# A change to a kernel

A Trainium2 kernel in raw Bass. Each change is traced through the code before it is run; then its result is given, and at the end why.

## The inputs

From the reference program:

~~~python
D_MODEL = 2048
BATCH = 1
SEQ = 256
DEPTH = 2
EPS = 1e-6
NEG = -1e30
QB = 128
MLA_HEADS = 8
MLA_Q_RANK = 384
MLA_KV_RANK = 128
MLA_NOPE = 64
MLA_ROPE = 32
MLA_V = 64
MLA_QK = MLA_NOPE + MLA_ROPE
ROPE_THETA = 10000.0
DIL_HEADS = 12
DIL_HD = 64
DIL_W = DIL_HEADS * DIL_HD
DIL_PATTERNS = ((128, 1), (512, 4), (2048, 16))
N_BUCKETS = 32
BUCKET_MAX_DIST = 1024
ML_HEADS = 4
ML_HD = 192
ML_W = ML_HEADS * ML_HD
ML_CONV = 5
ML_CHUNK = 128
ML_F_BIAS_LO = 3.0
ML_F_BIAS_HI = 6.0
N_GROUPS = 4
EXPERTS_PER_GROUP = 4
N_EXPERTS = N_GROUPS * EXPERTS_PER_GROUP
MOE_TOPK = 2
D_EXPERT = 512
IN_SIZES = (MLA_Q_RANK, MLA_KV_RANK, MLA_ROPE, DIL_W, DIL_W, DIL_W, ML_W, ML_W, ML_W, 4 * ML_HEADS)
C_IN = sum(IN_SIZES)
D_MIX = MLA_HEADS * MLA_V + DIL_W + ML_W
kernel_name = 'hybrid_mla_dilated_mlstm_hmoe_encoder'
~~~

The reference program's inputs, by name, type and shape:

~~~text
x: float32 [1, 256, 2048]
positions: int32 [1, 256]
rel_bias: float32 [32, 12]
norm_mix: float32 [2, 2048]
w_in: float32 [2, 2048, 5168]
mla_norm_cq: float32 [2, 384]
mla_w_uq: float32 [2, 384, 768]
mla_norm_ckv: float32 [2, 128]
mla_w_ukv: float32 [2, 128, 1024]
mla_q_norm: float32 [2, 96]
mla_k_norm: float32 [2, 96]
dil_q_norm: float32 [2, 64]
dil_k_norm: float32 [2, 64]
ml_conv_w: float32 [2, 5, 768]
ml_conv_b: float32 [2, 768]
ml_w_q: float32 [2, 4, 192, 192]
ml_w_k: float32 [2, 4, 192, 192]
ml_gate_bias: float32 [2, 2, 2, 4]
ml_out_norm: float32 [2, 768]
w_out: float32 [2, 2048, 2048]
norm_ffn: float32 [2, 2048]
router_group_w: float32 [2, 2048, 4]
router_group_b: float32 [2, 4]
router_expert_w: float32 [2, 2048, 16]
router_expert_b: float32 [2, 16]
moe_w_gate: float32 [2, 16, 2048, 512]
moe_w_up: float32 [2, 16, 2048, 512]
moe_w_down: float32 [2, 16, 512, 2048]
~~~

## The kernel

This version passes the check below. Parts that the changes do not touch are left out, as marked.

~~~python
from contextlib import ExitStack
import numpy as np
import concourse.bass as bass
from concourse import mybir
F32 = mybir.dt.float32
I32 = mybir.dt.int32
ALU = mybir.AluOpType
ACT = mybir.ActivationFunctionType
AX = mybir.AxisListType.X
P = 128
S = 256
NT = S // P
D = 2048
KT = D // P
DEPTH = 2
EPS = 1e-6
NEG = -1e30
H_A, QR, KVR, NOPE, ROPE, DV_A = 8, 384, 128, 64, 32, 64
# ... lines 19 to 21 left out
H_D, HD_D = 12, 64
# ... lines 23 to 25 left out
H_M, HD_M, TAPS = 4, 192, 5
W_M = H_M * HD_M
CB = HD_M // 2
NCB = W_M // CB
NG, EPG, F_E = 4, 4, 512
# ... lines 31 to 37 left out
MG = KR + ROPE
DQ = MG + 4 * H_M
# ... lines 40 to 44 left out
C_PR = MO + W_M
CH = 256
SLOT = KT * CH
NSLOT = 6
N_MAIN = (C_IN - D_DQ - 4 * H_M) // CH
N_SEQ = N_MAIN - W_M // CH
N_UB = W_M // P
UC = 2 * N_UB * HD_M
K_A = KT - W_M // P
TILES = SLOT // CH
N_OUT = D // CH
# ... lines 56 to 70 left out
MLSTM_AT = {1 + 2 * h: h for h in range(H_M + 1)}
H_TOP = HD_M - P
MIX_AT = 14
PRODUCTS = ("p1", "p6", "c11", "w", "p5", "c21", "c12")
STEP_AFTER = {"p6": 0, "w": 1, "p5": 2, "c12": 3}
DILATED_AFTER = {(5, "p6"): 20, (5, "w"): 21, (5, "c21"): 22, (6, "p1"): 23, (6, "c11"): 24, (6, "p5"): 25, (6, "c12"): 26}
N_PAIR = N_SEQ // 2
HK = KT // 2
# ... lines 79 to 85 left out
GROUPS = 4
def t5_buckets(rel):
    half = N_BUCKETS // 2
# ... lines 89 to 111 left out
class Uses:
    def __init__(self, n):
        self.n, self.at = n, {}
        self.count = {"pre": [0] * n, "layer": [0] * n}
        self.part = "pre"
    def once(self, name, r):
        c = self.count[self.part]
        self.at[name] = (self.part, r, c[r])
        c[r] += 1
    def where(self, name):
        return self.at[name][1]
    def before(self, name, l=0):
        part, r, k = self.at[name]
        if part == "pre":
            return k
# ... lines 127 to 132 stand in the diff
    b.part = "layer"
    for j in range(3):
        b.once(f"c{j}", 4 + j)
# ... lines 136 to 146 left out
    for u in range(N_PAIR):
        for name in PRODUCTS:
            b.once(f"{name}_{u}", (u + (name in ("p6", "w", "c21"))) % 2)
            at = step_of(u, name)
            if at is not None:
                if at == 3:
                    b.once("gcols", 2)
                plan_step(b, at)
    for j in range(2 * N_PAIR, N_SEQ):
        b.once(f"m{j}", N_PAIR % 2)
# ... lines 157 to 167 stand in the diff
                if h in (0, 2):
                    for j2 in range(2):
                        b.once(f"ms{h + j2}", ((5, 4), (2, 3))[h // 2][j2])
                if h == 1:
# ... lines 172 to 178 stand in the diff
        b.once(f"ob{j}", j % 2)
    b.once("route", 5)
    b.once("ss2", 6)
# ... lines 182 to 213 left out
    if at in MLA_AT:
# ... lines 215 to 229 left out
def plan_queries_keys(b, g):
    for n, c in enumerate("abc"):
        b.once(f"mq{c}{g}", 2 + n)
    if g == 0:
        b.once("w0", 6)
        b.once("w1", 7)
# ... lines 236 to 242 stand in the diff
AFTER_SUMS = "A1"
def plan_slots():
    r = Uses(NSLOT + 3)
    r.part = "layer"
    order, held = [5, 0, 1, 2, 3, 4], set()
    latest = {}
    for name in FRONT:
# ... lines 250 to 262 left out
    rank = {n: i for i, n in enumerate(FRONT)}
    rank["mw"] = rank["A1"] + 0.5
    experts = [IN_BIAS] + sorted(range(NSLOT), key=lambda n: rank[latest[n]]) + [IN_XN, IN_PR]
    for j, name in enumerate(EXPERT):
        r.once(name, experts[j % len(experts)])
    return r
BANKS, SLOTS = plan_banks(), plan_slots()
# ... lines 270 to 276 stand in the diff
LAST_READER.update({f"dn{half}{j}_{i}": f"dy{2 * half + 1}_{i}" for half in range(2) for j in range(2) for i in range(NE // 2)})
class Steps:
    def __init__(self, eng, sem):
        self.eng, self.sem, self.n = eng, sem, 0
    def did(self, ins):
        ins.then_inc(self.sem, 1)
        self.n += 1
    def wait(self):
        self.eng.wait_ge(self.sem, self.n)
def build(nc, a, consts, onehot, lncount, out):
    with ExitStack() as ctx:
# ... lines 288 to 292 left out
        X = sb("X", [P, KT, S])
        XN = sb("XN", [P, KT, S])
        PR = sb("PR", [P, NT, C_PR])
# ... lines 296 to 337 left out
        at = KT * S
# ... lines 339 to 360 left out
        w_rt = scr[:, 2560:2560 + KT * P // GROUPS].rearrange("p (k n) -> p k n", k=KT)
# ... lines 362 to 372 left out
        xnf = XN[:, :, :].rearrange("p k s -> p (k s)")
# ... lines 374 to 383 left out
        def y_t(k):
            if k < 4:
                return PR[:, k // 2, k % 2 * S:(k % 2 + 1) * S]
            if k < 10:
                return PR[:, :, DQ + (k - 4) * P:DQ + (k - 3) * P]
            return XN[:, k, :]
# ... lines 390 to 406 left out
        const_in, bias_in, bias_out, pos_in, rw_in, done = map(
            sem, ("const_in", "bias_in", "bias_out", "pos_in", "rw_in", "done"))
# ... lines 409 to 412 left out
        def signal(name):
            return stages[name][0], 1
        def after(name, l, j=0, i=None, stride=0):
            s, n = stages[name]
            return s, l * n + (j + 1) + (0 if i is None else i * stride)
        for name, n in (("sq", 4), ("sq_sum", 1), ("xg_even", KT // 2), ("xg_odd", KT // 2), ("rstd_x", 1), ("xn_n", 1), ("a_sums", 1), ("w_sums", 3 * N_PAIR), ("lat_std", 1), ("lat_n", 1),
                        ("a_roped", 1), ("a_sq", 1), ("a_ss", 1), ("a_std", 1), ("a_n", 1),
# ... lines 420 to 425 stand in the diff
            return ps[:, BANKS.where(name), :]
        def ready(name, l=0):
            return psum_full[BANKS.where(name)], BANKS.before(name, l) + 1
        def freed(name, l=0):
            return psum_free[BANKS.where(name)], BANKS.before(name, l)
        def copied(name, l=0):
            return psum_free[BANKS.where(name)], BANKS.before(name, l) + 1
        def made(name):
            return psum_full[BANKS.where(name)], 1
        def read(name):
            return psum_free[BANKS.where(name)], 1
        def slot(name):
            s = SLOTS.where(name)
            return ring[:, s, :] if s < NSLOT else spare[s]
        def empty(name, l):
# ... lines 441 to 447 left out
            if SLOTS.where(name) == IN_BIAS:
                return copied(f"ds{H_D - 1}", l)
            if SLOTS.where(name) in (IN_XN, IN_PR):
                return ready(f"ob{N_OUT - 1}", l)
            return ready(LAST_READER[before], l - 1) if l else None
        def loaded(name, l):
            s = SLOTS.where(name)
            return slot_full[s], 16 * (SLOTS.before(name, l) + 1)
        a_sum = X[:, :, :].rearrange("p k s -> p (k s)").rearrange("p (n k s) -> p n k s", n=4, k=HK)
# ... lines 457 to 462 stand in the diff
        SWEEP_BLOCKS = [(w, half) for half in range(2) for w in ("moe_w_gate", "moe_w_up")] + [("moe_w_down", half) for half in range(2)]
        def wait_alone(eng, semaphore, value):
# ... lines 465 to 467 left out
        def sweep_due(eng):
            return (eng.value_load(fi[0:1, 1:2], min_val=0, max_val=DEPTH), eng.value_load(fi[0:1, 0:1], min_val=0, max_val=1))
        block = ctx.enter_context(nc.Block())
        @block.sync
        def _(sp):
            sp.dma_start(par[:, :, :], a["params"]).then_inc(par_in, 16)
            def load_x(q):
                sp.dma_start(X[:, 4 * q:4 * q + 4, :], a["x_t"][:, 4 * q:4 * q + 4, :]).then_inc(x_in[q], 16)
            def load(name, l, src, width=SLOT):
                due = empty(name, l)
                if due:
                    sp.wait_ge(*due)
                sp.dma_start(slot(name)[:, 0:width], src).then_inc(slot_full[SLOTS.where(name)], 16)
            for l in range(DEPTH):
                due, half = empty("c0", l), HK * LAT[0][1]
                if due:
                    sp.wait_ge(*due)
# ... lines 485 to 487 left out
                sp.dma_start(slot("c0")[:, 0:half], a["w_lat0"][l][:, 0:half]).then_inc(c0_half, 16)
# ... lines 489 to 491 left out
                sp.dma_start(slot("c0")[:, half:2 * half], a["w_lat0"][l][:, half:2 * half]).then_inc(slot_full[SLOTS.where("c0")], 16)
                for j in (1, 2):
                    load(f"c{j}", l, a["w_lat12"][l, j - 1], width=KT * LAT[j][1])
                load("up", l, a["w_up"][l], width=3 * W_D + 1024)
                for j in range(W_M // CH):
                    load(f"mu{j}", l, a["w_main"][l, 3 * W_D // CH + j])
                load("mw", l, a["w_mqk"][l], width=UC)
                for j in range(3 * W_D // CH):
# ... lines 500 to 507 stand in the diff
                    load(f"B{j}", l, a["w_out_b"][l, j])
                for i in range(NE // 2):
                    for half in range(2):
                        for n, w in (("g", "moe_w_gate"), ("u", "moe_w_up")):
                            for j in range(2):
                                load(f"{n}{half}{j}_{i}", l, a[w][l, 2 * i + j, half])
                    for half in range(2):
                        for j in range(2):
                            load(f"dn{half}{j}_{i}", l, a["moe_w_down"][l, 2 * i + j, half])
                def half_of(w, e, half):
                    return a[w][l, :, half].rearrange("e p c -> e (p c)")[bass.ds(e, 1), :].rearrange("e (p c) -> (e p) c", p=P)
                wait_alone(sp, *after("flags", l))
                runs, due = sweep_due(sp)
                with sp.If(due > 0):
                    with sp.Fori(0, NE) as e:
                        sp.wait_ge(sweep_dve, runs * SWEEP_DVE + 4 + e * 2)
                        for n, (w, half) in enumerate(SWEEP_BLOCKS):
                            sp.dma_start(ring[:, n, :], half_of(w, e, half)).then_inc(sweep_load, 16)
                    wait_alone(sp, sweep_dve, runs * SWEEP_DVE + SWEEP_DVE)
            for q in range(4):
                for k in range(2):
                    sp.wait_ge(*copied(f"sc{2 * q + k}_{NE // 2 - 1}", DEPTH - 1))
                sp.dma_start(out[:, 4 * q:4 * q + 4, :], X[:, 4 * q:4 * q + 4, :]).then_inc(done, 16)
            sp.wait_ge(done, 16 * 4)
        @block.gpsimd
        def _(pool):
# ... lines 534 to 542 left out
            pool.dma_start(BIAS[:, :, :], bass.AP(bias_dram.tensor, 0, [[1, P], [2 * S, H_D], [1, S + P]])).then_inc(bias_out, 16)
            pool.wait_ge(bias_out, 32)
            for l in range(DEPTH):
                if l:
                    for k in range(KT // 2):
                        pool.wait_ge(*copied(f"sc{k}_{NE // 2 - 1}", l - 1))
                    pool.dma_start(x_dram, X[:, :, :]).then_inc(x_out, 16)
                    last = [n for n in EXPERT if SLOTS.where(n) == IN_BIAS][-1]
                    pool.wait_ge(*ready(LAST_READER[last], l - 1))
                    pool.wait_ge(*ready("mu0", l))
                    pool.dma_start(BIAS[:, :, :], bass.AP(bias_dram.tensor, 0, [[1, P], [2 * S, H_D], [1, S + P]])).then_inc(bias_out, 16)
# ... lines 554 to 556 left out
                pool.dma_start(X[:, :, :], x_dram if l else a["x_t"]).then_inc(x_back, 16)
            pool.wait_ge(x_back, 16 * DEPTH)
            pool.wait_ge(bias_out, 32 + 16 * (DEPTH - 1))
        @block.tensor
        def _(pe):
            def mm(o, lhsT, rhs, start=True, stop=True):
                return pe.matmul(o, lhsT, rhs, start=start, stop=stop, skip_group_check=True)
# ... lines 564 to 568 left out
            def project(name, l, w, t):
                if t == 0:
                    pe.wait_ge(*freed(name, l))
# ... lines 572 to 574 left out
                if t == NT - 1:
                    last.then_inc(*made(name))
            def attention(kind, pairs, s, l):
                if s >= 3:
                    u = s - 3
                    name = f"{kind}o{u}"
                    pe.wait_ge(*freed(name, l))
# ... lines 582 to 588 left out
                    last.then_inc(*made(name))
                if 1 <= s <= pairs:
                    u = s - 1
                    for j in range(2):
                        pe.wait_ge(*freed(f"{kind}s{2 * u + j}", l))
                        pe.wait_ge(*copied(f"{kind}t{u}{j if kind == 'a' else 0}", l))
                    for t in range(NT):
                        for j in range(2):
                            qk = qkT[0:QK_A, u % 2, j, :] if kind == "a" else qkT[j * HD_D:(j + 1) * HD_D, u % 2, 0, :]
                            last = mm(bank(f"{kind}s{2 * u + j}")[:, t * S:(t + 1) * S], qk[:, t * P:(t + 1) * P], qk[:, S:2 * S])
                            if t == NT - 1:
                                last.then_inc(*made(f"{kind}s{2 * u + j}"))
                if 2 <= s <= pairs + 1:
                    u = s - 2
                    for j in range(2):
# ... lines 604 to 611 left out
                        last.then_inc(*made(name))
                if s < pairs and kind == "d":
                    pe.wait_ge(*freed(f"dt{s}0", l))
# ... lines 615 to 618 left out
                    last.then_inc(*made(f"dt{s}0"))
                if s < pairs and kind == "a":
                    for j in range(2):
                        name, h = f"at{s}{j}", 2 * s + j
                        pe.wait_ge(*freed(name, l))
# ... lines 624 to 627 left out
                        last.then_inc(*made(name))
            def project_u(m, l):
                name = f"mu{m}"
                w = slot(name).rearrange("p (k c) -> p k c", k=KT)
                pe.wait_ge(*loaded(name, l))
                pe.wait_ge(*freed(name, l))
# ... lines 634 to 636 left out
                last.then_inc(*made(name))
            def queries_keys(g, l):
# ... lines 639 to 641 left out
                for i in "abc":
                    pe.wait_ge(*freed(f"mq{i}{g}", l))
                if g == 0:
                    pe.wait_ge(*after("uc_ready", l))
                    pe.wait_ge(*loaded("mw", l))
                for n in range(2):
# ... lines 648 to 654 left out
                    if n == 1:
                        last_a.then_inc(*made(f"mqa{g}"))
                        last_b.then_inc(*made(f"mqb{g}"))
                    mm(o[1][top, :], w_qk[top, n, b, P:HD_M], uc[top, b, :], False, True)
                    last = mm(o[1][low, :], w_qk[low, n, b, 0:H_TOP], uc[low, b, :], False, True)
                last.then_inc(*made(f"mqc{g}"))
            def row_of_maxima(h, l):
                name = f"w{h}"
                pe.wait_ge(*freed(name, l))
                for d in range(2):
                    last = mm(bank(name)[:, d * S:(d + 1) * S], K[0:H_M, h:h + 1].to_broadcast([H_M, P]), grow(d, 0))
                last.then_inc(*made(name))
            def scores(g, l):
                for c in "abc":
                    pe.wait_ge(*copied(f"mq{c}{g}", l))
                for j in range(2):
                    pe.wait_ge(*freed(f"ms{2 * g + j}", l))
                for s in range(NT):
# ... lines 673 to 675 left out
                    for j in range(2):
                        rows = slice(j * H_TOP, (j + 1) * H_TOP)
                        last = mm(o[j], mqk[rows, 1, 1, s * P:(s + 1) * P], mqk[rows, 0, 1, :], False, True)
                        if s == NT - 1:
                            last.then_inc(*made(f"ms{2 * g + j}"))
            def values(g, l):
                pe.wait_ge(*copied(f"ms{g}", l))
                for d in range(2):
                    name = f"n{g}{d}"
                    pe.wait_ge(*freed(name, l))
# ... lines 686 to 691 left out
                    last.then_inc(*made(name))
            def mixed(l):
                pe.wait_ge(*after("y_ml", l))
                for j in range(5, KT // 2):
                    name = f"y{j}"
                    pe.wait_ge(*freed(name, l))
                    for q in range(2):
                        kk = 2 * j + q
                        c = MU + (kk - 10) * P
# ... lines 701 to 716 stand in the diff
                pe.wait_ge(*freed("c0", l))
                w = slot("c0")[:, 0:KT * LAT[0][1]].rearrange("p (k c) -> p k c", k=KT)
                for t in range(NT):
                    for k in range(KT):
                        if t == 0:
                            if k == 0:
                                pe.wait_ge(c0_half, 16 * (l + 1))
                            if k == HK:
                                pe.wait_ge(*loaded("c0", l))
                            pe.wait_ge(*after(("xg_even", "xg_odd")[k % 2], l, k // 2))
                        last = mm(bank("c0")[:, t * CH:t * CH + LAT[0][1]], XN[:, k, t * P:(t + 1) * P], w[:, k, :], k == 0, k == KT - 1)
                last.then_inc(*made("c0"))
                for j, n in ((1, LAT[1][1]), (2, LAT[2][1])):
                    pe.wait_ge(*loaded(f"c{j}", l))
                    for t in range(NT):
                        project(f"c{j}", l, slot(f"c{j}")[:, 0:KT * n].rearrange("p (k c) -> p k c", k=KT), t)
                        if j == 1 and t == 0:
                            pe.wait_ge(*freed("ssq", l))
# ... lines 735 to 738 left out
                            last.then_inc(*made("ssq"))
                if l == 0:
                    pe.wait_ge(bias_in, 48)
                    mm(bank("bias")[0:H_D, :], rb, oh).then_inc(*made("bias"))
                project_u(0, l)
                pe.wait_ge(*after("lat_n", l))
                for t in range(NT):
                    pe.wait_ge(*freed(f"lat{t}", l))
                    for k in range(4):
                        last = pe.transpose(bank(f"lat{t}")[:, k * P:(k + 1) * P], PR[:, t, k * P:(k + 1) * P], ident)
                    last.then_inc(*made(f"lat{t}"))
                project_u(1, l)
                pe.wait_ge(*loaded("up", l))
                pe.wait_ge(*copied("lat1", l))
                for t in range(NT):
                    for j in range(4):
                        name = f"up{t}{j}"
                        pe.wait_ge(*freed(name, l))
# ... lines 757 to 763 left out
                        last.then_inc(*made(name))
# ... lines 765 to 767 left out
                for d in range(2):
                    pe.wait_ge(*freed(f"rows{d}", l))
# ... lines 770 to 773 left out
                    last.then_inc(*made(f"rows{d}"))
                def main(j, t):
                    if t == 0:
                        pe.wait_ge(*loaded(f"m{j}", l))
                    project(f"m{j}", l, slot(f"m{j}").rearrange("p (k c) -> p k c", k=KT), t)
                def product(name, u):
                    A, B = [[XN[:, k * HK:(k + 1) * HK, t * P:(t + 1) * P] for k in range(2)] for t in range(2)], (w_of(2 * u), w_of(2 * u + 1))
                    lhs, rhs, half, first = {
# ... lines 782 to 785 left out
                    if name == "p1":
                        for j in range(2):
                            pe.wait_ge(*loaded(f"m{2 * u + j}", l))
                    if name in ("p6", "w", "c21"):
                        pe.wait_ge(*after("w_sums", l, 3 * u + ("p6", "w", "c21").index(name)))
                    if name == "p6" and u == 0:
                        pe.wait_ge(*after("a_sums", l))
                    name = f"{name}_{u}"
                    pe.wait_ge(*freed(name, l))
                    for k in range(HK):
                        last = mm(bank(name)[:, half * CH:(half + 1) * CH], lhs[:, k, :], rhs[:, k, :], first and k == 0, k == HK - 1)
                    last.then_inc(*made(name))
                def step(at):
                    if at == 3:
                        pe.wait_ge(*freed("gcols", l))
# ... lines 801 to 806 left out
                        last.then_inc(*made("gcols"))
# ... lines 808 to 822 left out
                for j in range(2 * N_PAIR, N_SEQ):
                    for t in range(NT):
                        main(j, t)
                        step(NT * j + t - 1)
                queries_keys(0, l)
                for h in range(2):
# ... lines 829 to 844 stand in the diff
                                scores(h // 2, l)
                            if h == 1:
# ... lines 847 to 853 stand in the diff
                def by_token(j):
                    t, g = j // (KT // 4), j % (KT // 4)
                    pe.wait_ge(*freed(f"xt{j}", l))
                    for q in range(4):
                        last = pe.transpose(bank(f"xt{j}")[:, q * P:(q + 1) * P], X[:, 4 * g + q, t * P:(t + 1) * P], ident)
                    last.then_inc(*made(f"xt{j}"))
                def route(j):
                    pe.wait_ge(*copied(f"ob{j}", l))
                    if j == 0:
                        pe.wait_ge(*after("w_rg", l))
                        pe.wait_ge(*freed("route", l))
                    n = P // GROUPS
                    for k in (2 * j, 2 * j + 1):
                        g = k % GROUPS
                        last = mm(bank("route")[g * n:(g + 1) * n, 0:S], w_rt[:, k, :], X[:, k, :], k < GROUPS, k >= KT - GROUPS)
                    if j == N_OUT - 1:
# ... lines 870 to 876 stand in the diff
                route(N_OUT - 1)
                by_token(1)
                by_token(2)
                pe.wait_ge(*freed("ss2", l))
                pe.wait_ge(*after("acc2", l, N_OUT - 1))
# ... lines 882 to 884 left out
                last.then_inc(*made("ss2"))
                pe.wait_ge(*freed("lg", l))
# ... lines 887 to 889 left out
                last.then_inc(*made("lg"))
# ... lines 891 to 894 left out
                pe.wait_ge(*freed("rank", l))
# ... lines 896 to 899 left out
                mm(o[:, NE:2 * NE], tri, picked[:, 1, 0:NE], False, True).then_inc(*made("rank"))
                pe.wait_ge(*freed("count", l))
                mm(bank("count")[:, 0:NE], ones[:, :], picked[:, 0, 0:NE], True, False)
                mm(bank("count")[:, 0:NE], ones[:, :], picked[:, 1, 0:NE], False, True).then_inc(*made("count"))
                def gather(i):
                    pe.wait_ge(*after("gm", l, i))
                    for n in range(4):
                        name = f"gx{n}_{i}"
                        pe.wait_ge(*freed(name, l))
# ... lines 909 to 912 left out
                        last.then_inc(*made(name))
                def expert(n, i):
                    name = f"{n}_{i}"
                    w = [slot(f"{n}{j}_{i}").rearrange("p (k c) -> p k c", k=KT) for j in range(2)]
                    for j in range(2):
                        pe.wait_ge(*loaded(f"{n}{j}_{i}", l))
                    pe.wait_ge(*freed(name, l))
# ... lines 920 to 923 left out
                    last.then_inc(*made(name))
                def turn_h(half, i):
                    name = f"ht{half}_{i}"
                    pe.wait_ge(*copied(f"u{half}_{i}", l))
                    pe.wait_ge(*freed(name, l))
                    for q in range(2):
                        last = pe.transpose(bank(name)[:, q * 2 * CAP:(q + 1) * 2 * CAP], gated[:, (2 * half + q) * P:(2 * half + q + 1) * P], ident)
                    last.then_inc(*made(name))
                def scatter(i, ks):
                    for k in ks:
                        name = f"sc{k}_{i}"
                        pe.wait_ge(*freed(name, l))
                        for q in range(2):
                            last = mm(bank(name)[:, q * S:(q + 1) * S], Y[:, (2 * k + q) * P:(2 * k + q + 1) * P], Sw)
                        last.then_inc(*made(name))
# ... lines 939 to 947 left out
                for i in range(NE // 2):
# ... lines 949 to 963 left out
                    pe.wait_ge(*freed(f"sw_{i}", l))
# ... lines 965 to 967 left out
                    last.then_inc(*made(f"sw_{i}"))
# ... lines 969 to 1036 left out
        def cells(u):
# ... lines 1038 to 1041 left out
            one, two = of(2 * u), of(2 * u + 1)
# ... lines 1043 to 1055 left out
        def _(dve):
# ... lines 1057 to 1161 left out
            for l in range(DEPTH):
# ... lines 1163 to 1242 left out
                dve.tensor_tensor(a_sum[:, 3], quarter[0][1], a_sum[:, 1], ALU.subtract).then_inc(*signal("a_sums"))
# ... lines 1244 to 1312 left out
                def step(at):
# ... lines 1314 to 1333 left out
                    if at == 15:
                        dve.tensor_copy(PR[:, :, MV + HD_M:MV + W_V:HD_M + 1], ones[:, 0:NT * H_M].rearrange("p (t h) -> p t h", t=NT)).then_inc(*signal("v_ones"))
# ... lines 1336 to 1378 left out
                def divisors(g):
# ... lines 1380 to 1383 left out
                    own.wait()
# ... lines 1385 to 1387 left out
                    own.wait()
                    do(dve.tensor_tensor(dn[:, 0, :, :], dn[:, 0, :, :], em[:, :, :, g], ALU.max))
                    dve.reciprocal(dn[:, 1, :, :], dn[:, 0, :, :]).then_inc(*signal("r_ready"))
                def both_ways(g):
                    dve.wait_ge(*after("r_ready", l, g))
                    dve.wait_ge(*copied(f"n{g}0", l))
                    for t in range(NT):
                        h_row = PR[:, t, MU + g * HD_M:MU + (g + 1) * HD_M]
                        ins = dve.scalar_tensor_tensor(h_row, bank(f"n{g}1")[:, t * S:t * S + HD_M], dn[:, 1, 1, t:t + 1], h_row, ALU.mult, ALU.add)
                    ins.then_inc(*read(f"n{g}1"))
                def add_out(name, j):
# ... lines 1399 to 1404 stand in the diff
                    for t in range(NT):
                        for h in range(H_M):
                            y, o = (PR[:, t, c + h * HD_M:c + (h + 1) * HD_M] for c in (MU, MO))
# ... lines 1408 to 1410 left out
                    for j in (5, 7):
                        dve.wait_ge(*ready(f"y{j}", l))
                        for q in range(2):
# ... lines 1414 to 1431 stand in the diff
                                divisors(h - 1)
                            if h in (0, 2):
                                weighted(h)
                            if h == 0:
                                weighted(1)
                            if h == 1:
                                last_rows(1)
                            if h in (1, 2):
# ... lines 1440 to 1449 stand in the diff
                        dve.tensor_copy(sq_acc, sq_x[:, 0, :]).then_inc(*signal("acc2"))
                    else:
# ... lines 1452 to 1455 left out
                own.did(dve.memset(routed, 0.0))
# ... lines 1457 to 1469 left out
                own.wait()
# ... lines 1471 to 1475 left out
                def first_of(o, x, top, keys, n):
                    for t in range(NT):
                        own.did(dve.scalar_tensor_tensor(o[:, t, :], x[:, t, :], top[:, t:t + 1], keys, ALU.is_equal, ALU.mult))
                    own.wait()
# ... lines 1480 to 1482 left out
                dve.tensor_tensor(rt[:, 0, :, 0:NG], g4, over(rs1[:, 0, :], NG), ALU.subtract).then_inc(*signal("e_in"))
# ... lines 1484 to 1492 left out
                dve.tensor_tensor(rs1[:, 6, :], rs1[:, 5, :], rs1[:, 4, :], ALU.subtract).then_inc(*signal("e_in"))
# ... lines 1494 to 1498 left out
                dve.tensor_tensor(rank[:, :, 0:NE], bank("rank")[:, 0:2 * NE].rearrange("p (t e) -> p t e", t=NT), picked[:, :, 0:NE],
                                  ALU.subtract).then_inc(*read("rank"))
# ... lines 1501 to 1515 left out
                own.wait()
# ... lines 1517 to 1596 left out
        def _(act):
# ... lines 1598 to 1616 left out
            for l in range(DEPTH):
# ... lines 1618 to 1782 left out
                for j in range(N_OUT):
                    for q in range(2):
# ... lines 1785 to 1794 left out
                        if 2 * j + q == MIX_AT:
                            own.wait()
                            act.activation(std_m[:, :, :].rearrange("p h t -> p (h t)"), ss_m[:, :, :].rearrange("p h t -> p (h t)"), ACT.Sqrt, bias=eps[:, 0:1], scale=1.0 / HD_M).then_inc(*signal("m_std"))
                            act.wait_ge(*ready("y6", l))
                            for n in range(2):
                                kk = 12 + n
# ... lines 1801 to 1805 left out
                for j in range(N_OUT):
                    act.wait_ge(*copied(f"ob{j}", l))
                    if j >= 2:
                        act.wait_ge(*after("acc2", l, j - 2))
                    act.activation(sq_x[:, j % 2, :], X[:, 2 * j:2 * j + 2, :].rearrange("p k s -> p (k s)"), ACT.Square).then_inc(*signal("sq2"))
# ... lines 1811 to 1831 left out
                for i in range(NE // 2):
                    for half in range(2):
                        act.wait_ge(*ready(f"g{half}_{i}", l))
                        act.activation(sgs[:, half * CH:(half + 1) * CH], bank(f"g{half}_{i}")[0:2 * CAP, 0:CH], ACT.Silu).then_inc(*read(f"g{half}_{i}"))
# ... lines 1836 to 1855 left out
def tiled(w, cols):
    lead, (rows, c) = w.shape[:-2], w.shape[-2:]
    w = w.reshape(*lead, rows // P, P, c // cols, cols)
    n = len(lead)
    w = w.transpose(*range(n), n + 2, n + 1, n, n + 3)
    return w.reshape(*lead, c // cols, P, rows // P * cols)
def laid_out(inputs):
# ... lines 1863 to 1867 left out
    def by_chunk(rows):
        tiles = rows.reshape(DEPTH, -1, P, N_OUT, CH).transpose(0, 3, 1, 2, 4).reshape(DEPTH, -1, TILES, P, CH)
        return tiles.transpose(0, 1, 3, 2, 4).reshape(DEPTH, -1, P, SLOT)
    router = np.concatenate([w["router_group_w"], w["router_expert_w"], np.zeros((DEPTH, D, P // GROUPS - NG - NE), np.float32)], axis=2)
    def columns(*rows):
        return np.concatenate([r.reshape(DEPTH, -1, P) for r in rows], axis=1).transpose(2, 0, 1)
    params = columns(w["norm_mix"], w["norm_ffn"], w["mla_norm_cq"], w["mla_norm_ckv"], w["ml_out_norm"],
                     np.tile(w["dil_q_norm"], 2), np.tile(w["dil_k_norm"], 2), w["ml_conv_w"], w["ml_conv_b"])
    params96 = np.stack([w["mla_q_norm"], w["mla_k_norm"]], axis=1).transpose(2, 0, 1)
    biases = np.concatenate([w["ml_gate_bias"].reshape(DEPTH, -1), w["router_group_b"], w["router_expert_b"]], axis=1)
# ... lines 1878 to 1884 stand in the diff
    import concourse.bacc as bacc
    from concourse.bass_utils import run_bass_kernel_spmd
    nc = bacc.Bacc("TRN2", target_bir_lowering=False, num_devices=1, dynamic_dma_scratch_size=4096)
    arrays, aps = {}, {}
    consts = dict(zip(("consts", "onehot", "lncount"), shape_constants()))
    for name, value in [(n, inputs[n]) for n in INPUTS] + list(laid_out(inputs).items()) + list(consts.items()):
# ... lines 1891 to 1897 left out
~~~

## The check

Each version is built for the chip and then run in the instruction-level simulator with its race detector on. The run must end, and the outputs must be finite and agree with the reference within bounds. A version can fail by a data race, a semaphore race, a deadlock, NaN or inf, wrong values, a read of memory that it has not written, or a refusal by the build. The simulator fills memory that was never written with NaN and refuses most reads of bytes that still belong to an earlier tile.

## Change 1, to the kernel above

~~~diff
--- before.py
+++ after.py
@@ -127,6 +127,10 @@
         return self.count["pre"][r] + l * self.count["layer"][r] + k
 SCATTER_BANKS = (1, 2, 0, 1, 2, 0, 1, 2)
 LAST_BANKS = (1, 2, 3, 0, 1, 2, 3, 0)
+N_APAIR = N_OUT // 2
+HA = K_A // 2
+HALF_A = HA * CH
+A_ROWS = (0, 1, 4, 5, 6, 2, 3, 7, 8, 9)
 def plan_banks():
     b = Uses(8)
     b.once("bias", 0)
@@ -157,11 +161,14 @@
         for t in range(NT):
             plan_step(b, NT * j + t - 1)
     plan_queries_keys(b, 0)
-    for j in range(N_OUT):
-        b.once(f"oa{j}", j % 2)
-        for q in range(2):
-            if 2 * j + q in MLSTM_AT:
-                h = MLSTM_AT[2 * j + q]
+    for u in range(N_APAIR):
+        for name in PRODUCTS:
+            b.once(f"a{name}_{u}", (u + (name in ("p6", "w", "c21"))) % 2)
+            if name not in STEP_AFTER:
+                continue
+            at = 4 * u + STEP_AFTER[name]
+            if at in MLSTM_AT:
+                h = MLSTM_AT[at]
                 if h >= 1:
                     b.once(f"n{h - 1}0", 6)
                     b.once(f"n{h - 1}1", 7)
@@ -172,7 +179,7 @@
                     plan_queries_keys(b, 1)
                 if h == 2:
                     b.once("w3", 5)
-            if 2 * j + q == MIX_AT:
+            if at == MIX_AT:
                 for y in range(5, KT // 2):
                     b.once(f"y{y}", y - 3)
     for j in range(N_OUT):
@@ -236,7 +243,7 @@
     else:
         b.once("w2", 5)
 FRONT = [f"c{j}" for j in range(3)] + ["up"] + [f"mu{j}" for j in range(3)] + ["mw"] + [f"m{j}" for j in range(N_SEQ)]
-FRONT += [f"A{j}" for j in range(N_OUT * K_A // TILES)] + [f"B{j}" for j in range(N_OUT * (KT - K_A) // TILES)]
+FRONT += [f"A{j}" for j in range(N_OUT)] + [f"B{j}" for j in range(N_OUT * (KT - K_A) // TILES)]
 EXPERT = [f"{n}{j}_{i}" for i in range(NE // 2) for n in ("g0", "u0", "g1", "u1", "dn0", "dn1") for j in range(2)]
 IN_XN, IN_PR, IN_BIAS = NSLOT, NSLOT + 1, NSLOT + 2
 SUMS_SLOT = 3
@@ -270,7 +277,7 @@
 DIAGONAL = (((0, 0, 0), (S, 1, 1)), ((0, 0, 0), (S, 1, 1)))
 ACROSS = ((P, 1, 0), (P, 0, 1))
 LAST_READER = {"up": "up13", "mw": f"mqc{H_M // 2 - 1}"}
-LAST_READER.update({f"A{i}": f"oa{(TILES * (i + 1) - 1) // K_A}" for i in range(N_OUT * K_A // TILES)})
+LAST_READER.update({f"A{j}": f"a{('c21', 'c12')[j % 2]}_{j // 2}" for j in range(N_OUT)})
 LAST_READER.update({f"B{i}": f"ob{(TILES * (i + 1) - 1) // (KT - K_A)}" for i in range(N_OUT * (KT - K_A) // TILES)})
 LAST_READER.update({f"m{j}": f"{('c21', 'c12')[j % 2]}_{j // 2}" for j in range(2 * N_PAIR)})
 LAST_READER.update({f"{n}{j}_{i}": f"{n}_{i}" for n in ("g0", "u0", "g1", "u1") for j in range(2) for i in range(NE // 2)})
@@ -420,6 +427,7 @@
                         ("d_sq", 2), ("d_ss", 2), ("u_conv", 1), ("v_ones", 1), ("rb", 1), ("d_std", 1), ("d_n", 1), ("nmax", H_A), ("d_exp", H_D), ("p_scaled", H_A + H_D),
                         ("gate_b", 1), ("gate_ln", 2), ("rows_ready", 2), ("em_ready", 1), ("uc_ready", 1),
                         ("masked", H_M), ("r_ready", H_M), ("m_std", 1), ("o_gate", 1), ("y_ml", 1), ("w_rg", 1), ("sq2", N_OUT), ("acc2", N_OUT),
+                        ("ya_sums", 2), ("a1", N_APAIR), ("a2", N_APAIR), ("a3", N_APAIR), ("a4", N_APAIR),
                         ("e_in", 2), ("e_exp", 2), ("picked", 1), ("flags", 1), ("gm", NE // 2), ("gw", NE // 2)):
             stage(name, n)
         def bank(name):
@@ -457,6 +465,14 @@
         w_sum = ring[:, SUMS_SLOT, :].rearrange("p (n k c) -> p n k c", n=2, k=HK)
         def w_of(j):
             return slot(f"m{j}").rearrange("p (k c) -> p k c", k=KT)
+        ya_sum = xnf[:, 0:4 * HA * P].rearrange("p (n k s) -> p n k s", n=4, k=HA)
+        def ya_pieces(t, kk):
+            return (PR[:, kk, 0:2 * S].rearrange("p (k s) -> p k s", k=2)[:, :, t * P:(t + 1) * P],
+                    PR[:, t, DQ + 3 * kk * P:DQ + 3 * (kk + 1) * P].rearrange("p (k s) -> p k s", k=3))
+        def ya_tile(t, kk, i):
+            return ya_pieces(t, kk)[0][:, i, :] if i < 2 else ya_pieces(t, kk)[1][:, i - 2, :]
+        def a_part(j, n):
+            return slot(f"A{j}")[:, n * HALF_A:(n + 1) * HALF_A]
         def heads(t, off, n, w):
             return PR[:, t, off:off + n * w].rearrange("p (h w) -> p h w", h=n)
         SWEEP_DVE, SWEEP_PE = 4 + 2 * NE, 3 + 3 * NE
@@ -500,8 +516,8 @@
                     load(f"m{j}", l, a["w_main"][l, j])
                 for j in range(3 * W_D // CH, N_SEQ):
                     load(f"m{j}", l, a["w_main"][l, W_M // CH + j])
-                for j in range(N_OUT * K_A // TILES):
-                    load(f"A{j}", l, a["w_out_a"][l, j])
+                for j in range(N_OUT):
+                    load(f"A{j}", l, a["w_out_a"][l, j], width=2 * HALF_A)
                 sp.wait_ge(*copied(f"do{H_D // 2 - 1}", l))
                 sp.dma_start(w_rt.rearrange("p k c -> p (k c)"), a["w_router"][l]).then_inc(rw_in, 16)
                 for j in range(N_OUT * (KT - K_A) // TILES):
@@ -701,16 +717,38 @@
                         for t in range(NT):
                             last = pe.transpose(bank(name)[:, q * S + t * P:q * S + (t + 1) * P], PR[:, t, c:c + P], ident)
                     last.then_inc(*made(name))
-            def project_out(part, j, q, l):
-                name, ks = f"o{part}{j}", (range(K_A) if part == "a" else range(K_A, KT))
+            def product_a(name, u, l):
+                one, two = 2 * u, 2 * u + 1
+                w, y, half, first = {
+                    "p1": (a_part(one, 0), (0, 0), 0, True), "p6": (a_part(two, 2), 1, 0, True),
+                    "c11": (a_part(one, 1), (0, 1), 0, False), "w": (a_part(two, 0), 2, 0, False),
+                    "p5": (a_part(one, 2), 0, 1, True), "c21": (a_part(one, 1), (1, 1), 0, False),
+                    "c12": (a_part(two, 1), 3, 1, False)}[name]
+                if name == "p1":
+                    pe.wait_ge(*loaded(f"A{one}", l))
+                    pe.wait_ge(*loaded(f"A{two}", l))
+                if name in ("p6", "w", "p5", "c21"):
+                    pe.wait_ge(*after({"p6": "a2", "w": "a3", "p5": "a1", "c21": "a4"}[name], l, u))
+                if u == 0 and name in ("p6", "w"):
+                    pe.wait_ge(*after("ya_sums", l, ("p6", "w").index(name)))
+                name = f"a{name}_{u}"
+                pe.wait_ge(*freed(name, l))
+                for q in range(2):
+                    for i in range(HA):
+                        rhs = ya_sum[:, y, i, :] if type(y) is int else ya_tile(*y, i)
+                        last = mm(bank(name)[:, half * CH + q * P:half * CH + (q + 1) * P], w[:, i * CH + q * P:i * CH + (q + 1) * P], rhs,
+                                  first and q == 0 and i == 0, i == HA - 1)
+                last.then_inc(*made(name))
+            def project_out(j, q, l):
+                name, n_k = f"ob{j}", KT - K_A
                 if q == 0:
                     pe.wait_ge(*freed(name, l))
-                for n, k in enumerate(ks):
-                    at = j * len(ks) + n
-                    if q == 0 and (n == 0 or at % TILES == 0):
-                        pe.wait_ge(*loaded(f"{part.upper()}{at // TILES}", l))
-                    w = slot(f"{part.upper()}{at // TILES}")[:, at % TILES * CH:(at % TILES + 1) * CH]
-                    last = mm(bank(name)[:, q * S:(q + 1) * S], w[:, q * P:(q + 1) * P], y_t(k), n == 0, n == len(ks) - 1)
+                for k in range(n_k):
+                    at = j * n_k + k
+                    if q == 0 and (k == 0 or at % TILES == 0):
+                        pe.wait_ge(*loaded(f"B{at // TILES}", l))
+                    w = slot(f"B{at // TILES}")[:, at % TILES * CH:(at % TILES + 1) * CH]
+                    last = mm(bank(name)[:, q * S:(q + 1) * S], w[:, q * P:(q + 1) * P], y_t(K_A + k), k == 0, k == n_k - 1)
                 if q == 1:
                     last.then_inc(*made(name))
             for l in range(DEPTH):
@@ -829,16 +867,19 @@
                     row_of_maxima(h, l)
                 pe.wait_ge(*copied(f"ao{H_A // 2 - 1}", l))
                 pe.wait_ge(*copied(f"do{H_D // 2 - 1}", l))
-                for j in range(N_OUT):
-                    for q in range(2):
-                        project_out("a", j, q, l)
-                        if 2 * j + q in MLSTM_AT:
-                            h = MLSTM_AT[2 * j + q]
+                for u in range(N_APAIR):
+                    for name in PRODUCTS:
+                        product_a(name, u, l)
+                        if name not in STEP_AFTER:
+                            continue
+                        at = 4 * u + STEP_AFTER[name]
+                        if at in MLSTM_AT:
+                            h = MLSTM_AT[at]
                             if h == 1:
                                 pe.wait_ge(*after("v_ones", l))
-                                for u in range((N_SEQ - 6) // 2, (N_SEQ - 3) // 2):
-                                    for name in ("c11", "p5", "c21", "c12"):
-                                        pe.wait_ge(*copied(f"{name}_{u}", l))
+                                for u2 in range((N_SEQ - 6) // 2, (N_SEQ - 3) // 2):
+                                    for n2 in ("c11", "p5", "c21", "c12"):
+                                        pe.wait_ge(*copied(f"{n2}_{u2}", l))
                             if h >= 1:
                                 values(h - 1, l)
                             if h in (0, 2):
@@ -847,7 +888,7 @@
                                 queries_keys(1, l)
                             if h in (1, 2):
                                 row_of_maxima(h + 1, l)
-                        if 2 * j + q == MIX_AT:
+                        if at == MIX_AT:
                             mixed(l)
                 for q in range(5, KT // 2):
                     pe.wait_ge(*copied(f"y{q}", l))
@@ -870,7 +911,7 @@
                         last.then_inc(*made("route"))
                 for j in range(N_OUT):
                     for q in range(2):
-                        project_out("b", j, q, l)
+                        project_out(j, q, l)
                     if j >= 1:
                         route(j - 1)
                 by_token(0)
@@ -1399,6 +1440,52 @@
                     dve.wait_ge(*ready(name, l))
                     x = X[:, 2 * j:2 * j + 2, :].rearrange("p k s -> p (k s)")
                     return dve.tensor_tensor(x, x, bank(name), ALU.add).then_inc(*read(name))
+                def a_sums(n, u):
+                    one, two = 2 * u, 2 * u + 1
+                    t1, t2 = a_part(one, 2), a_part(two, 2)
+                    if n == 1:
+                        for j in (one, two):
+                            dve.wait_ge(*loaded(f"A{j}", l))
+                        dve.tensor_tensor(t1, a_part(two, 0), a_part(one, 0), ALU.subtract).then_inc(*signal("a1"))
+                    elif n == 2:
+                        dve.wait_ge(*after("a1", l, u))
+                        dve.tensor_tensor(t2, a_part(two, 1), t1, ALU.subtract).then_inc(*signal("a2"))
+                    elif n == 3:
+                        dve.tensor_tensor(a_part(two, 0), a_part(two, 1), a_part(two, 0), ALU.subtract).then_inc(*signal("a3"))
+                    else:
+                        dve.wait_ge(*ready(f"ac11_{u}", l))
+                        dve.wait_ge(*after("a2", l, u))
+                        dve.tensor_tensor(a_part(one, 1), a_part(one, 1), t2, ALU.subtract).then_inc(*signal("a4"))
+                def ya_sums():
+                    dve.wait_ge(*ready(f"m{N_SEQ - 1}", l))
+                    dve.wait_ge(*copied(f"ao{H_A // 2 - 1}", l))
+                    dve.wait_ge(*copied(f"do{H_D // 2 - 1}", l))
+                    at = (slice(0, 2), slice(2, HA))
+                    for i in range(2):
+                        own.did(dve.tensor_tensor(ya_sum[:, 0, at[i], :], ya_pieces(1, 0)[i], ya_pieces(1, 1)[i], ALU.add))
+                    own.wait()
+                    for i in range(2):
+                        ins = dve.tensor_tensor(ya_sum[:, 1, at[i], :], ya_sum[:, 0, at[i], :], ya_pieces(0, 0)[i], ALU.subtract)
+                    ins.then_inc(*signal("ya_sums"))
+                    for i in range(2):
+                        own.did(dve.tensor_tensor(ya_sum[:, 2, at[i], :], ya_pieces(0, 0)[i], ya_pieces(1, 0)[i], ALU.subtract))
+                    dve.wait_ge(*after("ya_sums", l, 0))
+                    own.wait()
+                    for i in range(2):
+                        ins = dve.tensor_tensor(ya_sum[:, 3, at[i], :], ya_pieces(0, 1)[i], ya_sum[:, 1, at[i], :], ALU.subtract)
+                    ins.then_inc(*signal("ya_sums"))
+                def evict_a(name, u):
+                    dve.wait_ge(*ready(f"a{name}_{u}", l))
+                    behind = {"p6": "p1", "w": "p1", "p5": "w", "c21": "p1", "c12": "p6"}
+                    if name in behind:
+                        dve.wait_ge(*copied(f"a{behind[name]}_{u}", l))
+                    o = bank(f"a{name}_{u}")[:, CH * (name in ("p5", "c12")):][:, 0:CH].rearrange("p (q s) -> p q s", q=2)
+                    one, two = (X[:, 4 * u + 2 * j:4 * u + 2 * j + 2, :].rearrange("p k (t s) -> p k t s", t=2) for j in range(2))
+                    if name == "p1":
+                        dve.tensor_tensor(two, two, o.unsqueeze(2).to_broadcast([P, 2, 2, P]), ALU.add)
+                    x = {"p1": one[:, :, 1, :], "p6": two[:, :, 0, :], "p5": two[:, :, 1, :], "c11": one[:, :, 0, :],
+                         "w": two[:, :, 1, :], "c12": two[:, :, 0, :], "c21": one[:, :, 1, :]}[name]
+                    dve.tensor_tensor(x, x, o, ALU.add).then_inc(*read(f"a{name}_{u}"))
                 def mix(l):
                     dve.wait_ge(*after("m_std", l))
                     do(dve.reciprocal(rstd_m[:, :, :], std_m[:, :, :]))
@@ -1414,18 +1501,27 @@
                             kk = 2 * j + q
                             ins = dve.tensor_scalar(XN[:, kk, :], bank(f"y{j}")[:, q * S:(q + 1) * S], pcol(l, R_MLO + kk - 10), None, ALU.mult)
                         ins.then_inc(*read(f"y{j}"))
+                for n in (1, 2, 3):
+                    a_sums(n, 0)
+                ya_sums()
                 dve.wait_ge(rw_in, (l + 1) * 16)
                 dve.tensor_tensor(w_rt, w_rt, par[:, l, R_FFN:R_FFN + KT].unsqueeze(2).to_broadcast([P, KT, P // GROUPS]), ALU.mult).then_inc(*signal("w_rg"))
                 last_rows(0)
                 masked(0)
                 masked(1)
                 dve.wait_ge(x_back, 16 * (l + 1))
-                for j in range(N_OUT):
-                    for q in range(2):
-                        if q == 1:
-                            add_out(f"oa{j}", j)
-                        if 2 * j + q in MLSTM_AT:
-                            h = MLSTM_AT[2 * j + q]
+                for u in range(N_APAIR):
+                    for name in PRODUCTS:
+                        evict_a(name, u)
+                        if name == "c11":
+                            a_sums(4, u)
+                        if name in ("c11", "w", "p5") and u + 1 < N_APAIR:
+                            a_sums(("c11", "w", "p5").index(name) + 1, u + 1)
+                        if name not in STEP_AFTER:
+                            continue
+                        at = 4 * u + STEP_AFTER[name]
+                        if at in MLSTM_AT:
+                            h = MLSTM_AT[at]
                             if h == 3:
                                 weighted(3)
                             if h >= 1:
@@ -1440,10 +1536,11 @@
                                 masked(h + 1)
                             if h >= 1:
                                 both_ways(h - 1)
-                        if 2 * j + q == MIX_AT:
+                        if at == MIX_AT:
                             mix(l)
                 for j in range(N_OUT):
-                    dve.wait_ge(*copied(f"oa{j}", l))
+                    for n in ("c21", "p5", "c12"):
+                        dve.wait_ge(*copied(f"a{n}_{j // 2}", l))
                     add_out(f"ob{j}", j)
                     dve.wait_ge(*after("sq2", l, j))
                     if j == 0:
@@ -1878,7 +1975,7 @@
     x_t = w["x"][0].T.reshape(KT, P, S).transpose(1, 0, 2)
     return {"w_lat0": tiled(early[:, :, :LAT[1][0]], LAT[0][1])[:, 0], "w_lat12": tiled(early[:, :, LAT[1][0]:], LAT[1][1]),
             "w_main": tiled(w_in[:, :, D_DQ:C_IN - 4 * H_M], CH), "w_up": up, "w_mqk": mqk,
-            "w_out_a": by_chunk(w["w_out"][:, :K_A * P]), "w_out_b": by_chunk(w["w_out"][:, K_A * P:]), "w_router": tiled(router, P // GROUPS)[:, 0], "params": params, "params96": params96, "biases": biases, "x_t": x_t,
+            "w_out_a": w["w_out"][:, :K_A * P].reshape(DEPTH, K_A, P, N_OUT, CH)[:, list(A_ROWS)].transpose(0, 3, 2, 1, 4).reshape(DEPTH, N_OUT, P, 2 * HALF_A), "w_out_b": by_chunk(w["w_out"][:, K_A * P:]), "w_router": tiled(router, P // GROUPS)[:, 0], "params": params, "params96": params96, "biases": biases, "x_t": x_t,
             "moe_w_gate": tiled(w["moe_w_gate"], CH), "moe_w_up": tiled(w["moe_w_up"], CH),
             "moe_w_down": tiled(w["moe_w_down"], 4 * CH)}
 def kernel(**inputs):
~~~

### Trace

1. The diff, hunk by hunk.
 - Constants: `N_APAIR`, `HA`, `HALF_A`, `A_ROWS`.
 - `plan_banks`: `oa{j}` becomes seven products per pair, `ap1_u` to `ac12_u`, on banks 0 and 1; the step index is now `at = 4*u + STEP_AFTER[name]`.
 - `FRONT`: the number of A tiles goes from `N_OUT * K_A // TILES` to `N_OUT`.
 - `LAST_READER`: A tiles are released by `ac21_*` or `ac12_*`.
 - Stages: `ya_sums`, `a1` to `a4`.
 - Views: `ya_sum` in XN, `ya_pieces` in PR, `a_part` in a ring slot.
 - SP: loads A0 to A7, width 2560, ahead of the `w_rt` load.
 - PE: `product_a`; `project_out` kept for B only.
 - PE main loop: pairs and products, with the mLSTM pieces hung on `at`.
 - DVE: `a_sums`, `ya_sums`, `evict_a`; new order before and inside the loop; a triple wait before `ob`.
 - Host: `w_out_a` re-laid out.

2. Numbers. D = 2048 and CH = 256 give KT = 16 and N_OUT = 8. W_M = 768 gives K_A = 16 - 6 = 10. So HA = 5, HALF_A = 1280, N_APAIR = 4, SLOT = 4096, TILES = 16. A tiles: before 8*10/16 = 5, now 8. B tiles: 8*6/16 = 3, unchanged.

3. Is the algebra right? Write A for Y (t, kk) and B for the weights (kk, column block). `ya_sum` 0 is A21+A22 = S1, 1 is S1-A11 = S2, 2 is A11-A21 = S3, 3 is A12-S2 = S4. `a_sums` gives T1 = B12-B11, T2 = B22-T1, T3 = B22-B12, and B21-T2 = -T4. The banks hold P1, then P1+P2 (c11); P6, then P6+P7 (w), then P6+P7-P4 (c21); P5, then P5+P3 (c12). `evict_a` gives one/t0 = P1+P2, two/t0 = P1+P6+P5+P3, two/t1 = P1+P6+P7+P5, one/t1 = P1+P6+P7-P4. These are the four Winograd blocks; correct.

4. Does the weight layout match the activations? `ya_pieces(t, 0)` holds feature tiles 0, 1, 4, 5, 6 and kk = 1 holds 2, 3, 7, 8, 9, by comparison with `y_t`. `A_ROWS` is the same order. The transpose gives [DEPTH, 8, P, 10, 256], reshaped to 2560 columns, and `a_part(j, n)` picks half n. It closes.

5. Start flags. `first and q == 0 and i == 0` marks one matmul per bank start. The Trainium skill's PSUM page says a `first_mm` clears bits across the whole 2 KiB bank in the written quadrants, so q = 1 finds clear bits and overwrites. p5 starts in half 1 of the bank that held c11; its `freed` count includes the c11 read, and nothing accumulates in half 0 afterwards. c12 adds to p5's half 1. It closes.

6. Operand order on DVE and PE. T3 overwrites `a_part(two, 0)` after T1 has read it, since DVE has by then waited for `a1`; p1 does not read that part. a4 overwrites `a_part(one, 1)` only after `ready(ac11_u)`. T1 and T2 go to columns 2560..3839 of slots whose DMA has landed, within 4096. S2 waits for S1 through `own.wait()`; S4 waits for S2 through `after("ya_sums", l, 0)`. p5 reads S1 with only an `a1` wait, but p6 earlier on PE waited for `ya_sums`. These close.

7. XN columns 0..2559 are tiles 0..9; `mix` writes tiles 10, 11, 14 and 15, and ScalarE tiles 12 and 13. `ya_sums` waits for `m{N_SEQ - 1}`, the last printed projection reader. Other views of `xnf` may sit in the left-out lines, so this is not settled either way.

8. Space for A tiles: what does loading A6 and A7 wait for? SP's order in one layer is
 `for j in range(N_OUT): load(f"A{j}", ...)`, then `sp.wait_ge(*copied(f"do{H_D // 2 - 1}", l))`, then the `w_rt` DMA with `.then_inc(rw_in, 16)`, then B.
 `load` waits on `empty(name, l)` first, and SP's waits block everything behind them. The front tiles rotate over `order = [5, 0, 1, 2, 3, 4]`, six slots. Eight A tiles cannot be in six slots at once, so by A6 at the latest some A tile needs the slot of an earlier A tile.

9. Could spare slots in the left-out lines of `plan_slots` absorb the excess? IN_XN and IN_PR open only on `ready(f"ob{N_OUT - 1}", l)`, which comes later still; the sole other one is IN_BIAS. Even counting that, seven places cannot hold eight tiles. The conclusion does not depend on the unseen assignment.

10. What releases an earlier A tile? `LAST_READER` gives `ac21_{j//2}` or `ac12_{j//2}`. Take A0: `ac21_0`. On PE, `product_a("c21", 0, l)` waits for `a4` of pair 0. `a4` is signalled by `a_sums(4, 0)`, called in the DVE pair loop after `evict_a("c11", 0)`. A1 and later tiles wait on still later products. Even `ac11_0` needs `freed`, hence the DVE read of `ap1_0`, also inside that loop.

11. Can DVE reach the loop? Its printed order is `for n in (1, 2, 3): a_sums(n, 0)`, `ya_sums()`, then `dve.wait_ge(rw_in, (l + 1) * 16)`, then `w_rt` scaling, `last_rows(0)`, `masked(0)`, `masked(1)`, `x_back`, then the loop. At l = 0 it needs `rw_in` at 16. The printed increment of `rw_in` is the `w_rt` DMA, which SP issues after A7.

12. The cycle at l = 0: SP at A6 or before waits for an A-pair product; that product on PE waits for `a4` (or a freed bank) from DVE; DVE waits for `rw_in`; `rw_in` waits for SP to get past A7. Is there another engine that could break it? PE can do p1_0 (A0 and A1 loaded, bank free) and p6_0 (`a2` and `ya_sums`), then c11_0 waits for DVE to read `ap1_0`. Nothing moves after that.

13. Why the kernel before was free of it: five A tiles fit in six slots, each waiting only for front tiles such as `m*`, whose readers come before this section, so SP reached `w_rt` without any A reader. The growth from 5 to 8 tiles makes the cycle.

14. Remaining places, briefly. The pair loop's `at` values run 0..15, so all of `MLSTM_AT` (1, 3, 5, 7, 9) and `MIX_AT` 14 occur; 14 is p5 of u = 3. The `u2`/`n2` renaming avoids clobbering. The `ob` waits cover all reads of that pair's X. No fault earlier than the cycle appears.

15. Weighing: the arithmetic, layout and PSUM flags close; XN aliasing stays unseen. The SP/DVE cycle through `rw_in` arises on every schedule, already in the first layer. The forecast is a run that stops with SP waiting for a slot, PE for a bank and DVE for `rw_in`: a deadlock.

Verdict before the run: it deadlocks (chance of passing: 4 in 100).

### Result

The version deadlocked.

~~~text
DeadlockException: Deadlock detected!
simulate(): machine quiescent with 53 timeline(s) still parked — deadlock:
  core 0 I-109: parked on SemWait { wait: SyncWait { sync_type: semaphore, id: 115, ant_name: Some("psum_full1"), wait_mode: sem_ge_imm, wait_value: Some(29), wait_reg: None }, receive_overhead_ns: 0 }
  core 0 I-12458: parked on SemWait { wait: SyncWait { sync_type: semaphore, id: 179, ant_name: Some("masked"), wait_mode: sem_ge_imm, wait_value: Some(1), wait_reg: None }, receive_overhead_ns: 8 }
  core 0 I-1948: parked on SemWait { wait: SyncWait { sync_type: semaphore, id: 122, ant_name: Some("psum_free0"), wait_mode: sem_ge_imm, wait_value: Some(29), wait_reg: None }, receive_overhead_ns: 29 }
[cut]
~~~

## Trying a fix

Step 12 found it. In the message, which is cut, `psum_free0` at 29 is likely PE before `ac11_0`, `psum_full1` at 29 likely SP awaiting `ac21_0`, and `masked` at 1 a waiter behind DVE's `rw_in` wait. The router load must precede any reused A slot.

~~~diff
--- before.py
+++ after.py
@@ -518,7 +518,8 @@
                     load(f"m{j}", l, a["w_main"][l, W_M // CH + j])
                 for j in range(N_OUT):
+                    if j == N_OUT * K_A // TILES:
+                        sp.wait_ge(*copied(f"do{H_D // 2 - 1}", l))
+                        sp.dma_start(w_rt.rearrange("p k c -> p (k c)"), a["w_router"][l]).then_inc(rw_in, 16)
                     load(f"A{j}", l, a["w_out_a"][l, j], width=2 * HALF_A)
-                sp.wait_ge(*copied(f"do{H_D // 2 - 1}", l))
-                sp.dma_start(w_rt.rearrange("p k c -> p (k c)"), a["w_router"][l]).then_inc(rw_in, 16)
                 for j in range(N_OUT * (KT - K_A) // TILES):
                     load(f"B{j}", l, a["w_out_b"][l, j])
~~~

The router load now follows A0 to A4, as in the passing kernel, and its wait on `do5` needs no A product. DVE can enter the loop, read `ap1_0` and signal `a4`, which lets `ac21_0` run and SP refill slots. The counts of `rw_in` and every slot stay equal. The remaining risk is hidden: unseen users of XN columns 0 to 2559, or a race in the seven evictions. Chance of passing: 72 in 100.

The patched version passed the check.

The run confirms that the new order breaks the cycle in the simulator; the patched version was not run on a chip. It cures the fault and keeps the change. A5 to A7 now queue behind the `do5` wait. "The router load must precede any reused A slot" is too strong: PE needs `w_rg` only in `route(0)`, so DVE's `rw_in` wait and scaling could likely follow the pair loop instead. Tying the parked waits to their engines was a guess at left-out lines.

## Why change 1 failed

A load that waits for a slot holds up every DMA queued behind it on SP, so none of those DMAs may be one that the slot's reader depends on. The rule follows from SP's printed order. In the patched version A0 to A4 stand ahead of the `w_rt` DMA and it passes, so none of those five loads waits for an A product: the last reader of every A tile needs DVE to be past its `rw_in` wait.

A chip would hang too: the code leaves the waits unsatisfiable, which the Trainium skill's page on hangs lists as a cause (not run).

The trace in hindsight. Steps 8 to 12 decided it: the slot count, the release of A0 by `ac21_0`, and the `rw_in` wait ahead of the DVE loop. The bound in step 8, A6 at the latest, holds; the exact load that stops rests on the left-out slot assignment. The claim in step 13 that the old A tiles waited only for front tiles rested on left-out lines too. Step 7 left the reuse of XN open; the patched version keeps those lines and passes, which settles it for the simulator only.

To carry over. When a change makes more tiles pass through a fixed ring, or moves their last reader later, follow each load's slot wait on the issuing queue and check that no DMA queued behind it is what that reader's chain waits for.
